# A change to a kernel

A Trainium2 kernel in Tile for eight cores. Each change is traced through the code before it is run; then its result is given, and at the end why.

## The inputs

From the reference program:

~~~python
D_MODEL = 1024
BATCH = 1
SEQ = 1024
DEPTH = 1
CHUNK = 64
D_MIX = D_MODEL
D_A = D_MIX // 2
H_A = 4
C_A = D_A // H_A
MIX_BLOCK = 128
D_B = D_MIX - D_A
HEAD_DIM = 64
H_B = D_B // HEAD_DIM
KV_B = 2
GQA = H_B // KV_B
WINDOW = 128
WIN_CHUNKS = WINDOW // CHUNK
N_BUCKETS = 32
MAX_DISTANCE = 128
IN_WIDTH = 2 * D_A + D_B + 2 * KV_B * HEAD_DIM
D_FF = -(-8 * D_MODEL // (3 * 256)) * 256
EPS = 1e-6
NEG = -1e30
kernel_name = "hybrid_sgu_swa_sink_t5_trunk"
_drawn_inputs = setup_float32
def setup_float32(seed: int = 0) -> dict:
    key = jax.random.key(0)
    ks = jax.random.split(key, 18)
    f32 = jnp.float32
    nrm = lambda k, shape, s: jax.random.normal(k, shape, f32) * s
    return {
        "x": nrm(ks[0], (BATCH, SEQ, D_MODEL), 1.0),
        "mix_norm_g": 1.0 + nrm(ks[1], (DEPTH, D_MODEL), 0.05),
        "w_in": nrm(ks[2], (DEPTH, D_MODEL, IN_WIDTH), D_MODEL ** -0.5),
        "sgu_ln_g": 1.0 + nrm(ks[3], (DEPTH, D_A), 0.05),
        "sgu_ln_b": nrm(ks[4], (DEPTH, D_A), 0.02),
        "sgu_w": nrm(ks[5], (DEPTH, H_A, MIX_BLOCK, MIX_BLOCK), MIX_BLOCK ** -0.5),
        "sgu_b": 1.0 + nrm(ks[6], (DEPTH, H_A, MIX_BLOCK), 0.1),
        "sinks": nrm(ks[7], (DEPTH, H_B), 0.5),
        "rel_bias": nrm(ks[8], (N_BUCKETS, H_B), 0.5),
        "group_norm_g": 1.0 + nrm(ks[9], (DEPTH, D_MIX), 0.05),
        "w_out": nrm(ks[10], (DEPTH, D_MIX, D_MODEL), D_MIX ** -0.5),
        "ffn_norm_g": 1.0 + nrm(ks[11], (DEPTH, D_MODEL), 0.05),
        "w_gate": nrm(ks[12], (DEPTH, D_MODEL, D_FF), D_MODEL ** -0.5),
        "w_up": nrm(ks[13], (DEPTH, D_MODEL, D_FF), D_MODEL ** -0.5),
        "w_down": nrm(ks[14], (DEPTH, D_FF, D_MODEL), D_FF ** -0.5),
        "final_norm_g": 1.0 + nrm(ks[15], (D_MODEL,), 0.05),
    }
def setup_float32(seed=0):
    import zlib
    import numpy as np
    out = dict(_drawn_inputs(seed))
    spreads = {}
    factors = {'sgu_ln_g': 11.454, 'sgu_ln_b': 27.865, 'sinks': 46.696, 'sgu_b': 3.105}
    for name, (base, spread) in spreads.items():
        noise = np.random.default_rng([zlib.crc32(name.encode()), seed]).standard_normal(out[name].shape)
        drawn = base * np.exp(spread * noise) if base else spread * noise
        out[name] = __import__('jax').numpy.asarray(drawn.astype(out[name].dtype))
    for name, factor in factors.items():
        out[name] = (out[name] * factor).astype(out[name].dtype)
    return out
def setup_inputs():
    return {k: jnp.asarray(v).astype(jnp.bfloat16) for k, v in setup_float32(0).items()}
~~~

## The kernel

This version passes the check below.

~~~python
import math
import ml_dtypes
import numpy as np
from concourse import bass, mybir
from concourse.libnrt import PhysicalAddress, get_dma_mask_from_physical, logical_to_physical_core_id
BF = mybir.dt.bfloat16
F32 = mybir.dt.float32
POOL = mybir.EngineType.Pool
ACTF = mybir.ActivationFunctionType
ALU = mybir.AluOpType
AX = mybir.AxisListType
EPS = 1e-6
NF = 11
def input_shard_spec():
    return {
        "w_gate": (None, None, "hbm"),
        "w_up": (None, None, "hbm"),
    }
def core_of(arm, rank):
    log = arm.logical - arm.logical % 8 + rank
    pa = PhysicalAddress.from_phys(logical_to_physical_core_id(log, arm.node_id_4), arm.node_id_4)
    return pa, get_dma_mask_from_physical(arm.pa.phys, pa.phys)
def bucket(rel):
    n = abs(rel)
    if n < 8:
        v = n
    else:
        v = 8 + int(np.float32(np.log(np.float32(n) / np.float32(8))) / np.float32(math.log(16)) * np.float32(8))
        v = min(v, 15)
    return v + (16 if rel > 0 else 0)
def tables():
    bf = ml_dtypes.bfloat16
    tab = np.zeros((128, 448), np.float32)
    tab[:, 0:128] = np.eye(128)
    for q in range(128):
        tab[63 - q % 64, 128 + q] = 1.0
    tab[64, 128:192] = 1.0
    for s in range(191):
        tab[bucket(s - 127), 256 + s] = 8.0
    mask = np.zeros((8, 8, 128), np.float32)
    mask[0, :, :64] = -1e30
    blocks = np.zeros((4, 512), np.float32)
    for h in range(4):
        blocks[h, h * 128:(h + 1) * 128] = 1.0
    return {k: np.ascontiguousarray(v.astype(bf)) for k, v in
            dict(const=tab, mask=mask.reshape(8, 1024), blocks=blocks).items()}
def kernel(tc, ins, outs):
    nc = tc.nc
    out = outs[0]
    groups = [list(range(8))]
    tab = {k: nc.inline_tensor(v, name="tab_" + k) for k, v in tables().items()}
    pid = nc.partition_id()
    h = nc.snap(pid % 2)
    prev = (pid + 7) % 8
    with (
        tc.sbuf_pool(name="sb", bufs=1) as sb,
        tc.psum_pool(name="acc", bufs=6) as pacc,
        tc.psum_pool(name="ptr", bufs=2) as ptr,
        tc.tile_pool(name="dr", bufs=1, space=bass.MemoryType.DRAM) as dr,
    ):
        def S(name, shape, dt=BF, tag=None):
            return sb.tile(shape, dt, name=name, tag=tag or name)
        def acc(name, shape=(128, 512), dt=F32):
            return pacc.tile(list(shape), dt, name=name, tag="acc")
        def trp(name, shape):
            return ptr.tile(list(shape), BF, name=name, tag="tr")
        wz = S("wz", [128, 512])
        nc.vector.memset(wz[:], 0.0)
        eps_t = S("eps_t", [128, 1], F32)
        nc.vector.memset(eps_t[:], EPS)
        x = ins["x"][0]
        win = ins["w_in"][0].rearrange("(k p) c -> p k c", p=128)
        const = S("const", [128, 448])
        nc.scalar.dma_start(out=const[:], in_=tab["const"][:, :])
        ident = const[:, 0:128]
        flip = const[0:65, 128:256]
        onehot = const[0:32, 256:448]
        rb = S("rb", [32, 8])
        nc.scalar.dma_start(out=rb[:], in_=ins["rel_bias"][:, :])
        vec = S("vec", [24, 128])
        nc.scalar.dma_start(out=vec[0:8, :], in_=ins["mix_norm_g"][0].rearrange("(a b) -> a b", b=128))
        nc.scalar.dma_start(out=vec[8:16, :], in_=ins["group_norm_g"][0].rearrange("(a b) -> a b", b=128))
        nc.scalar.dma_start(out=vec[16:24, :], in_=ins["ffn_norm_g"][0].rearrange("(a b) -> a b", b=128))
        lnr = S("lnr", [1, 2, 512])
        nc.gpsimd.dma_start(out=lnr[:, 0, :], in_=ins["sgu_ln_g"][0:1, :])
        nc.gpsimd.dma_start(out=lnr[:, 1, :], in_=ins["sgu_ln_b"][0:1, :])
        sbt = S("sbt", [4, 128])
        nc.gpsimd.dma_start(out=sbt[:], in_=ins["sgu_b"][0])
        blocks = S("blocks", [4, 512])
        nc.gpsimd.dma_start(out=blocks[:], in_=tab["blocks"][:, :])
        warm = S("warm", [128, 1], F32)
        nc.scalar.activation(warm[:], eps_t[:], ACTF.Sqrt)
        xo = S("xo", [128, 1024])
        nc.sync.dma_start(out=xo[:], in_=x[bass.ds(pid * 128, 128), :])
        xh = S("xh", [64, 1024])
        nc.sync.dma_start(out=xh[:], in_=x[bass.ds(prev * 128 + 64, 64), :])
        wkv = S("wkv", [128, 8, 256])
        nc.sync.dma_start(out=wkv[:, 0:4, :], in_=win[:, 0:4, 1536:1792])
        nc.sync.dma_start(out=wkv[:, 4:8, :], in_=win[:, 4:8, 1536:1792])
        wq = S("wq", [128, 8, 512])
        nc.sync.dma_start(out=wq[:, :, 0:256], in_=win[:, :, 1024:1280])
        nc.sync.dma_start(out=wq[:, :, 256:512], in_=win[:, :, 1280:1536])
        biasu = S("biasu", [65, 8, 128])
        tsb = S("tsb", [8, 192])
        td = dr.tile([8, 192], BF, name="td")
        wva = S("wva", [128, 8, 512])
        wone = S("wone", [1, 128])
        nc.vector.memset(wone[:], 1.0)
        def spin(n, name):
            t = acc(name)
            for _ in range(n):
                nc.tensor.matmul(t[:], wz[:, 0:128], wz[:], start=True, stop=True)
        spin(3, "spin0")
        tps = acc("tps", [8, 192])
        nc.tensor.matmul(tps[:], rb[:], onehot, start=True, stop=True)
        nc.vector.tensor_copy(tsb[:], tps[:])
        nc.gpsimd.dma_start(out=td[:], in_=tsb[:])
        tda = td[:]
        nc.sync.dma_start(out=biasu[0:64, :, :], in_=bass.AP(tda.tensor, tda.offset, [[1, 64], [192, 8], [1, 128]]))
        nc.sync.dma_start(out=biasu[64:65, :, :].rearrange("p a b -> p (a b)"), in_=tab["mask"][bass.ds(pid, 1), :])
        sink = S("sink", [128, 8])
        nc.sync.dma_start(out=sink[:], in_=ins["sinks"][0:1, :].to_broadcast([128, 8]))
        nc.sync.dma_start(out=wva[:, 0:4, :], in_=win[:, 0:4, 512:1024])
        nc.sync.dma_start(out=wva[:, 4:8, :], in_=win[:, 4:8, 512:1024])
        sw = S("sw", [128, 4, 128])
        nc.sync.dma_start(out=sw[:], in_=ins["sgu_w"][0].rearrange("h p q -> p h q"))
        wu = S("wu", [128, 8, 512])
        nc.sync.dma_start(out=wu[:, 0:4, :], in_=win[:, 0:4, 0:512])
        nc.sync.dma_start(out=wu[:, 4:8, :], in_=win[:, 4:8, 0:512])
        wo = S("wo", [128, 8, 1024])
        wov = ins["w_out"][0].rearrange("(k p) c -> p k c", p=128)
        nc.sync.dma_start(out=wo[:, 4:8, :], in_=wov[:, 4:8, :])
        nc.sync.dma_start(out=wo[:, 0:4, 0:512], in_=wov[:, 0:4, 0:512])
        nc.sync.dma_start(out=wo[:, 0:4, 512:1024], in_=wov[:, 0:4, 512:1024])
        wgv = ins["w_gate"][0].rearrange("(k p) c -> p k c", p=128)
        wupv = ins["w_up"][0].rearrange("(k p) c -> p k c", p=128)
        chunks = [(0, 2), (2, 4), (4, 6), (6, 8), (8, 11)]
        wg, wup = [], []
        for i, (a, b) in enumerate(chunks):
            if i < 4:
                tg = S(f"wg{i}", [128, 8, (b - a) * 128])
                tu = S(f"wup{i}", [128, 8, (b - a) * 128])
            else:
                tg = S(f"wg{i}", [128, 8, 512], tag="wq")[:, :, 0:(b - a) * 128]
                tu = S(f"wup{i}", [128, 8, 512], tag="wva")[:, :, 0:(b - a) * 128]
            wg.append(tg)
            wup.append(tu)
        def load_chunk(i):
            a, b = chunks[i]
            nc.sync.dma_start(out=wg[i][:] if i < 4 else wg[i], in_=wgv[:, :, a * 128:b * 128])
            nc.sync.dma_start(out=wup[i][:] if i < 4 else wup[i], in_=wupv[:, :, a * 128:b * 128])
        load_chunk(0)
        load_chunk(1)
        wdn = [S(f"wdn{i}", [128, NF, 512]) for i in range(2)]
        gfin = S("gfin", [128, 512])
        gfin2 = S("gfin2", [128, 256])
        def load_rest():
            for i in range(2, len(chunks)):
                load_chunk(i)
            for i in range(2):
                row = h * 1408 if i == 0 else (1 - h) * 1408
                src = ins["w_down"][0][bass.ds(row, 1408), :].rearrange("(j p) (e b c) -> p j e b c", p=128, e=2, b=2)
                for ja, jb in ((0, 6), (6, 11)):
                    for e in range(2):
                        nc.sync.dma_start(out=wdn[i][:, ja:jb, e * 256:(e + 1) * 256],
                                          in_=src[:, ja:jb, e, bass.ds(h, 1), :].squeeze(2))
            fg = ins["final_norm_g"][:].rearrange("(e b c) -> b e c", e=2, b=2)[bass.ds(h, 1)]
            for e in range(2):
                nc.sync.dma_start(out=gfin[:, e * 256:(e + 1) * 256], in_=fg[:, e].to_broadcast([128, 256]))
                nc.sync.dma_start(out=gfin2[e * 64:(e + 1) * 64, :], in_=fg[:, e].to_broadcast([64, 256]))
        gat0 = S("gat0", [128, 4, 2, 512])
        gat1 = S("gat1", [128, 4, 2, 256])
        gat2 = S("gat2", [128, 4, 2, 256])
        gst0, gst1, gst2 = [S(f"gst{i}", [128, 4, 2], F32) for i in range(3)]
        h2T = S("h2T", [128, 2, 8, 128])
        res = S("res", [128, 2, 512])
        rbc = S("rbc", [128, 2, 128], F32)
        ones = S("ones", [128, 128], F32)
        nc.gpsimd.memset(ones[:], 1.0)
        gT = S("gT", [128, NF, 256])
        gP = S("gP", [128, NF, 256])
        nc.gpsimd.memset(gat0[:].rearrange("p a b c -> p (a b c)").bitcast(F32), 1.0)
        for t in (gat1, gat2):
            nc.gpsimd.memset(t[:].rearrange("p a b c -> p (a b c)").bitcast(F32), 1.0)
        for t in (gst0, gst1, gst2):
            nc.vector.memset(t[:], 1.0)
        fold = S("fold", [128, 128], F32)
        for c in range(2):
            nc.vector.tensor_tensor(fold[:, c * 64:(c + 1) * 64], ident[:, 0:64], ident[:, 64:128], ALU.add)
        mhalf = S("mhalf", [128, 4], F32)
        nc.vector.memset(mhalf[:], -0.5)
        scr = S("scr", [128, 1024])
        def rsqrt(name, src, width=1, scale=None, parts=128):
            t = S(name + "_e", [parts, width], F32)
            nc.vector.tensor_scalar(t[:], src, scale, EPS, ALU.mult, ALU.add)
            r = S(name + "_r", [parts, width], F32)
            nc.gpsimd.tensor_tensor(r[:], t[:], mhalf[0:parts, 0:width], ALU.pow)
            return r
        def x_norm(name, src, parts):
            ss = S(name + "_ss", [parts, 1], F32)
            nc.scalar.activation(scr[0:parts, :], src, ACTF.Square, accum_out=ss[:])
            rt = S(name + "_rt", [parts, 1], F32)
            nc.scalar.activation(rt[:], ss[:], ACTF.Sqrt, bias=eps_t[0:parts, :], scale=1.0 / 1024)
            r = S(name + "_r", [parts, 1], F32)
            nc.vector.reciprocal(r[:], rt[:])
            xn = S(name + "_n", [parts, 1024])
            nc.vector.tensor_scalar(xn[:], src, r[:], None, ALU.mult)
            return xn
        with (
            tc.collective(
                replica_groups=groups,
                shared_outs=[gat0[:], gat1[:], gat2[:], gst0[:], gst1[:], gst2[:], h2T[:], rbc[:], res[:], gP[:]],
                sems=11,
            ) as cc,
            tc.manual_schedule(engines={mybir.EngineType.PE, mybir.EngineType.Activation, mybir.EngineType.DVE}),
        ):
            sem_h, sem_r, sem_g0, sem_g1, sem_g2, sem_o0, sem_o1, sem_o2, sem_s0, sem_s1, sem_s2 = cc.sems
            vps = trp("vps", [128, 24])
            nc.tensor.transpose(vps[:], vec[:], ident[0:24, 0:24])
            cols = S("cols", [128, 24], F32)
            def gcols(a, n, w):
                return cols[:, a:a + n].unsqueeze(2).to_broadcast([128, n, w])
            nc.vector.tensor_copy(cols[:], vps[:])
            lnps = [acc(f"lnps{i}") for i in range(2)]
            lngb = S("lngb", [128, 2, 512])
            for i in range(2):
                nc.tensor.matmul(lnps[i][:], wone[:], lnr[:, i, :], start=True, stop=True)
            spin(4, "spin1")
            xon = x_norm("xo", xo[:], 128)
            xhn = x_norm("xh", xh[:], 64)
            nc.scalar.activation(warm[:], eps_t[:], ACTF.Exp)
            for i in range(2):
                nc.scalar.copy(lngb[:, i, :], lnps[i][:])
            hT = S("hT", [128, 8, 192])
            for n in range(2):
                tp = trp(f"xoT{n}", [128, 4, 128])
                for k in range(4):
                    nc.tensor.transpose(tp[:, k, :], xon[:, (n * 4 + k) * 128:(n * 4 + k + 1) * 128], ident)
                nc.vector.tensor_tensor(hT[:, n * 4:n * 4 + 4, 64:192], tp[:], gcols(n * 4, 4, 128), ALU.mult)
            tph = trp("xhT", [128, 8, 64])
            for k in range(8):
                nc.tensor.transpose(tph[:, k, :], xhn[:, k * 128:(k + 1) * 128], ident[0:64, 0:64])
            nc.vector.tensor_tensor(hT[:, :, 0:64], tph[:], gcols(0, 8, 64), ALU.mult)
            vw = S("vw", [128, 2, 2, 65])
            nc.gpsimd.memset(vw[:], 1.0)
            def v_proj(c):
                vp = acc(f"vp{c}", [128, 128])
                for k in range(8):
                    nc.tensor.matmul(vp[:], hT[:, k, c * 64:c * 64 + 128], wkv[:, k, 128:256],
                                     start=(k == 0), stop=(k == 7))
                nc.scalar.copy(vw[:, c, :, 0:64], vp[:].rearrange("p (g d) -> p g d", g=2))
            v_proj(1)
            kps = acc("kps", [128, 192])
            for k in range(8):
                nc.tensor.matmul(kps[:], wkv[:, k, 0:128], hT[:, k, :], start=(k == 0), stop=(k == 7))
            kT = S("kT", [128, 2, 192])
            nc.vector.tensor_copy(kT[:, 0, :], kps[:])
            qT = S("qT", [128, 4, 128])
            def q_proj(n):
                qps = acc(f"qps{n}", [128, 2, 128])
                for t in range(2):
                    for k in range(8):
                        c0 = (n * 2 + t) * 128
                        nc.tensor.matmul(qps[:, t, :], wq[:, k, c0:c0 + 128], hT[:, k, 64:192],
                                         start=(k == 0), stop=(k == 7))
                nc.vector.tensor_copy(qT[:, n * 2:n * 2 + 2, :], qps[:])
            q_proj(0)
            ksw = acc("ksw", [128, 192])
            for c in range(2):
                nc.tensor.matmul(ksw[c * 64:(c + 1) * 64, :], ident[:, (1 - c) * 64:(2 - c) * 64], kT[:, 0, :],
                                 start=True, stop=True, skip_group_check=True)
            nc.vector.tensor_copy(kT[:, 1, :], ksw[:])
            L = [acc(f"L{r}", [128, 4, 128]) for r in range(2)]
            bview = biasu[:].rearrange("p (t r) c -> p r t c", r=2)
            sview = sink[:].rearrange("p (t r) -> p r t", r=2)
            for r in range(2):
                nc.tensor.matmul(L[r][:], flip, bview[:, r], start=True, stop=False, skip_group_check=True)
            q_proj(1)
            for r in range(2):
                ps = slice(r * 64, (r + 1) * 64)
                for t in range(4):
                    for c in range(2):
                        nc.tensor.matmul(
                            L[r][c * 64:(c + 1) * 64, t, :], qT[ps, t, c * 64:(c + 1) * 64],
                            kT[ps, (t // 2) ^ r, c * 64:c * 64 + 128],
                            start=False, stop=(t == 3), skip_group_check=True)
            v_proj(0)
            mx = S("mx", [128, 2, 4], F32)
            m = S("m", [128, 2, 4], F32)
            nm = S("nm", [128, 2, 4], F32)
            sm = S("sm", [128, 2, 4], F32)
            p = S("p", [128, 8, 128])
            es = S("es", [128, 2, 4], F32)
            for r in range(2):
                nc.vector.reduce_max(mx[:, r, :], L[r][:], axis=AX.X)
                nc.vector.scalar_tensor_tensor(m[:, r, :], mx[:, r, :], 0.125, sview[:, r, :], ALU.mult, ALU.max)
                nc.vector.tensor_scalar(nm[:, r, :], m[:, r, :], -1.0, None, ALU.mult)
                for t in range(4):
                    hd = r * 4 + t
                    nc.scalar.activation(p[:, hd, :], L[r][:, t, :], ACTF.Exp,
                                         bias=nm[:, r, t:t + 1], scale=0.125)
            nc.vector.tensor_tensor(sm[:], sview, m[:], ALU.subtract)
            nc.scalar.activation(es[:], sm[:], ACTF.Exp)
            vaps = acc("vaps")
            for k in range(8):
                nc.tensor.matmul(vaps[:], hT[:, k, 64:192], wva[:, k, :], start=(k == 0), stop=(k == 7))
            vg = S("vg", [128, 512], F32)
            nc.scalar.activation(vg[:], vaps[:], ACTF.Gelu_apprx_tanh)
            pT = S("pT", [128, 8, 128])
            for r in range(2):
                ptp = trp(f"ptp{r}", [128, 4, 128])
                for t in range(4):
                    nc.tensor.transpose(ptp[:, t, :], p[:, r * 4 + t, :], ident)
                nc.vector.tensor_copy(pT[:, r * 4:(r + 1) * 4, :], ptp[:])
            ups = acc("ups")
            swT = S("swT", [128, 4, 128])
            swp = trp("swp", [128, 4, 128])
            for k in range(4):
                nc.tensor.transpose(swp[:, k, :], sw[:, k, :], ident)
            nc.vector.tensor_copy(swT[:], swp[:])
            nc.vector.memset(swT[64:128, :, 0:64], 0.0)
            def u_proj(ka, kb):
                for k in range(ka, kb):
                    nc.tensor.matmul(ups[:], hT[:, k, 64:192], wu[:, k, :], start=(k == 0), stop=(k == 7))
            u_proj(0, 4)
            den = S("den", [128, 8], F32)
            rden = S("rden", [128, 8], F32)
            yb = S("yb", [128, 512])
            yps = [acc(f"yps{g}", [128, 4, 65]) for g in range(2)]
            for hd in range(8):
                for c in range(2):
                    nc.tensor.matmul(yps[hd // 4][c * 64:(c + 1) * 64, hd % 4, :],
                                     pT[:, (hd % 2) * 4 + hd // 2, c * 64:(c + 1) * 64],
                                     vw[:, c, hd // 4, :], start=True, stop=True, skip_group_check=True)
            u_proj(4, 8)
            def y_evac(g):
                hs = slice(g * 4, g * 4 + 4)
                nc.vector.tensor_tensor(den[:, hs].rearrange("p (t r) -> p t r", r=2),
                                        yps[g][:, :, 64].rearrange("p (t r) -> p t r", r=2),
                                        es[:].rearrange("p r t -> p t r")[:, g * 2:g * 2 + 2], ALU.add)
                nc.vector.reciprocal(rden[:, hs], den[:, hs])
                nc.vector.tensor_tensor(yb[:, g * 256:(g + 1) * 256].rearrange("p (h c) -> p h c", c=64),
                                        yps[g][:, :, 0:64], rden[:, hs].unsqueeze(2).to_broadcast([128, 4, 64]), ALU.mult)
            y_evac(0)
            st = S("st", [128, 6], F32)
            nc.vector.bn_stats(st[:], vg[:])
            mv = S("mv", [128, 2], F32)
            nc.vector.bn_aggr(mv[:], st[:])
            rln = rsqrt("ln", mv[:, 1:2], scale=1.0)
            y_evac(1)
            yT = S("yT", [128, 8, 128])
            def transpose_group(base, name, src):
                t = trp(name, [128, 4, 128])
                for k in range(4):
                    nc.tensor.transpose(t[:, k, :], src[:, k * 128:(k + 1) * 128], ident)
                nc.vector.tensor_tensor(yT[:, base:base + 4, :], t[:], gcols(8 + base, 4, 128), ALU.mult)
            def group_rstd(name, src):
                ss = S(name + "_ss", [128, 1], F32)
                nc.scalar.activation(scr[:, 0:512], src, ACTF.Square, accum_out=ss[:])
                return rsqrt(name, ss[:], scale=1.0 / 512)
            vn = S("vn", [128, 512], F32)
            nc.vector.scalar_tensor_tensor(vn[:], vg[:], mv[:, 0:1], lngb[:, 0, :], ALU.subtract, ALU.mult)
            vn3 = S("vn3", [128, 512])
            nc.vector.scalar_tensor_tensor(vn3[:], vn[:], rln[:], lngb[:, 1, :], ALU.mult, ALU.add)
            transpose_group(4, "ybT", yb)
            spin(4, "spin2")
            ug = S("ug", [128, 512], F32)
            nc.scalar.activation(ug[:], ups[:], ACTF.Gelu_apprx_tanh)
            rb_ = group_rstd("gb", yb[:])
            tmid = S("tmid", [128, 1024], F32)
            opb = [acc(f"opb{n}") for n in range(2)]
            def out_b(n):
                sl = slice(n * 512, (n + 1) * 512)
                for k in range(4, 8):
                    nc.tensor.matmul(opb[n][:], yT[:, k, :], wo[:, k, sl], start=(k == 4), stop=(k == 7))
                nc.vector.scalar_tensor_tensor(tmid[:, sl], opb[n][:], rb_[:], xo[:, sl], ALU.mult, ALU.add)
            mixp = acc("mixp")
            nc.tensor.matmul(mixp[:], sbt[:], blocks[:], start=True, stop=False, skip_group_check=True)
            for k in range(4):
                nc.tensor.matmul(mixp[:, k * 128:(k + 1) * 128], swT[:, k, :], vn3[:, k * 128:(k + 1) * 128],
                                 start=False, stop=(k == 3), skip_group_check=True)
            ya = S("ya", [128, 512])
            nc.vector.tensor_tensor(ya[:], mixp[:], ug[:], ALU.mult)
            ra_ = group_rstd("ga", ya[:])
            yat = trp("yaT", [128, 4, 128])
            for k in range(4):
                nc.tensor.transpose(yat[:, k, :], ya[:, k * 128:(k + 1) * 128], ident)
            nc.vector.tensor_tensor(yT[:, 0:4, :], yat[:], gcols(8, 4, 128), ALU.mult)
            out_b(0)
            out_b(1)
            x1b = S("x1b", [128, 1024])
            ss2 = S("ss2", [128, 2], F32)
            opa = [acc(f"opa{n}") for n in range(2)]
            tx = []
            for n in range(2):
                sl = slice(n * 512, (n + 1) * 512)
                for k in range(4):
                    nc.tensor.matmul(opa[n][:], yT[:, k, :], wo[:, k, sl], start=(k == 0), stop=(k == 3))
            for n in range(2):
                sl = slice(n * 512, (n + 1) * 512)
                nc.vector.scalar_tensor_tensor(x1b[:, sl], opa[n][:], ra_[:], tmid[:, sl], ALU.mult, ALU.add)
                nc.scalar.activation(scr[:, sl], x1b[:, sl], ACTF.Square, accum_out=ss2[:, n:n + 1])
                t = trp(f"h2T{n}", [128, 4, 128])
                for k in range(4):
                    c0 = (n * 4 + k) * 128
                    nc.tensor.transpose(t[:, k, :], x1b[:, c0:c0 + 128], ident)
                tx.append(t)
            for n in range(2):
                nc.vector.tensor_tensor(h2T[:, 0, n * 4:(n + 1) * 4, :], tx[n][:], gcols(16 + n * 4, 4, 128), ALU.mult)
            def to_partner(msgs, sem):
                for arm in tc.SwitchCoreId([POOL], n=128):
                    s = arm.logical % 2
                    pa, mask = core_of(arm, (arm.logical % 8) ^ 1)
                    for dst, src, buf in msgs(s):
                        cc.remote_dma(dst, src, remote_sem=sem, pid=pa.pnc, routing_id=pa.rid, dma_engine_mask=mask)
                    cc.wait_inc(sem, len(msgs(s)) * mask.bit_count(), acquire=[m[2] for m in msgs(s)])
            to_partner(lambda s: [(h2T[:, 1], h2T[:, 0], h2T[:, 1])], sem_h)
            s2 = S("s2", [128, 1], F32)
            nc.vector.tensor_tensor(s2[:], ss2[:, 0:1], ss2[:, 1:2], ALU.add)
            r2 = rsqrt("f", s2[:], scale=1.0 / 1024)
            diag = S("diag", [128, 128], F32)
            nc.vector.tensor_scalar(diag[:], ident, r2[:], None, ALU.mult)
            def own_scale():
                rps = acc("rps", [128, 128])
                nc.tensor.matmul(rps[:], ones[:], diag[:], start=True, stop=True)
                nc.vector.tensor_copy(rbc[:, 0, :], rps[:])
                x1v = x1b[:].rearrange("p (e b c) -> p b e c", e=2, b=2)
                resv = res[:].rearrange("p s (e c) -> p s e c", e=2)
                nc.vector.tensor_copy(resv[:, bass.ds(h, 1)].squeeze(1), x1v[:, bass.ds(h, 1)].squeeze(1))
                resp = S("resp", [128, 512])
                nc.vector.tensor_copy(resp[:].rearrange("p (e c) -> p e c", e=2), x1v[:, bass.ds(1 - h, 1)].squeeze(1))
                to_partner(lambda s: [(rbc[:, 1], rbc[:, 0], rbc[:, 1]),
                                      (res[:, s], resp[:], res[:, 1 - s])], sem_r)
                for t in wg[2:] + wup[2:] + wdn:
                    nc.vector.memset(t[0:1, 0, 0:1], 0.0)
                load_rest()
            sends = {3: (0, 4, sem_g0), 7: (4, 8, sem_g1), 10: (8, 11, sem_g2)}
            where = {f: (i, (f - a) * 128) for i, (a, b) in enumerate(chunks) for f in range(a, b)}
            gss = [S(f"gs{i}", [128, 256], F32) for i in range(3)]
            uss = [S(f"us{i}", [128, 256]) for i in range(3)]
            sgs = [S(f"sg{i}", [128, 256]) for i in range(3)]
            gus = {}
            def gate_up(f, part):
                i, c0 = where[f]
                if f not in gus:
                    gus[f] = acc(f"gu{f}", [128, 2, 2, 128])
                for j, w in enumerate((wg[i], wup[i])):
                    for k in range(8):
                        if part is None:
                            o, rhs = gus[f][:, j], h2T[:, :, k, :]
                        else:
                            o, rhs = gus[f][:, j, part, :], h2T[:, part, k, :]
                        nc.tensor.matmul(o, w[:, k, c0:c0 + 128], rhs, start=(k == 0), stop=(k == 7),
                                         skip_group_check=True)
            def activate(f):
                gu, gs, us, sg = gus[f], gss[f % 3], uss[f % 3], sgs[f % 3]
                rb2 = rbc[:].rearrange("p a b -> p (a b)")
                nc.vector.tensor_tensor(gs[:], gu[:, 0].rearrange("p a b -> p (a b)"), rb2, ALU.mult)
                nc.scalar.activation(sg[:], gs[:], ACTF.Silu)
                nc.vector.tensor_tensor(us[:], gu[:, 1].rearrange("p a b -> p (a b)"), rb2, ALU.mult)
                nc.vector.tensor_tensor(gT[:, f, bass.ds(h * 128, 128)], sg[:, 0:128], us[:, 0:128], ALU.mult)
                nc.vector.tensor_tensor(gT[:, f, bass.ds((1 - h) * 128, 128)], sg[:, 128:256], us[:, 128:256], ALU.mult)
            gate_up(0, 0)
            gate_up(1, 0)
            own_scale()
            gate_up(0, 1)
            activate(0)
            gate_up(1, 1)
            activate(1)
            for f in range(2, NF):
                gate_up(f, None)
                activate(f)
                if f in sends:
                    fa, fb, sem = sends[f]
                    for arm in tc.SwitchCoreId([POOL], n=128):
                        pa, mask = core_of(arm, (arm.logical % 8) ^ 1)
                        cc.remote_dma(gP[:, fa:fb, :], gT[:, fa:fb, :], remote_sem=sem, pid=pa.pnc,
                                      routing_id=pa.rid, dma_engine_mask=mask)
                        cc.wait_inc(sem, mask.bit_count(), acquire=[gP[:, fa:fb, :]])
            nc.scalar.activation(warm[:], eps_t[:], ACTF.Sqrt)
            def to_root(msgs):
                for arm in tc.SwitchCoreId([POOL], n=128):
                    r = arm.logical % 8
                    if r:
                        pa, mask = core_of(arm, 0)
                        for dst, src, sem in msgs:
                            cc.remote_dma(dst(r // 2, r % 2), src, remote_sem=sem,
                                          pid=pa.pnc, routing_id=pa.rid, dma_engine_mask=mask)
            def gathered(waits):
                for arm in tc.SwitchCoreId([POOL], n=128):
                    if arm.logical % 8 == 0:
                        n = 0
                        for q in range(1, 8):
                            src = core_of(arm, q)[0]
                            n += get_dma_mask_from_physical(src.phys, arm.pa.phys).bit_count()
                        for sem, msgs, buf in waits:
                            cc.wait_inc(sem, n * msgs, acquire=[buf])
            def final_rstd(name, tot):
                rt = S(name + "_rt", [128, 4], F32)
                nc.scalar.activation(rt[:], tot, ACTF.Sqrt, bias=eps_t[:], scale=1.0 / 1024)
                rf = S(name + "_rf", [128, 4], F32)
                nc.vector.reciprocal(rf[:], rt[:])
                return rf
            ss3 = S("ss3", [128, 2], F32)
            for e in range(2):
                cs = slice(e * 256, (e + 1) * 256)
                dps = acc(f"dps0{e}", [128, 256])
                nc.tensor.matmul(dps[:], ident, res[:, 0, cs], start=True, stop=False)
                for i, g in enumerate((gT, gP)):
                    for j in range(NF):
                        nc.tensor.matmul(dps[:], g[:, j, 0:128], wdn[i][:, j, cs],
                                         start=False, stop=(i == 1 and j == NF - 1))
                nc.scalar.activation(scr[:, 0:256], dps[:], ACTF.Square, accum_out=ss3[:, e:e + 1])
                nc.vector.tensor_tensor(gat0[:, 0, 0, cs], dps[:], gfin[:, cs], ALU.mult)
                if e == 0:
                    to_root([(lambda a, b: gat0[:, a, b, 0:256], gat0[:, 0, 0, 0:256], sem_o0)])
            nc.vector.tensor_tensor(gst0[:, 0, 0:1], ss3[:, 0:1], ss3[:, 1:2], ALU.add)
            to_root([(lambda a, b: gst0[:, a, b:b + 1], gst0[:, 0, 0:1], sem_s0),
                     (lambda a, b: gat0[:, a, b, 256:512], gat0[:, 0, 0, 256:512], sem_o0)])
            gathered([(sem_s0, 1, gst0[:]), (sem_o0, 2, gat0[:])])
            def finish0():
                outt = S("outt", [128, 4, 1024], tag="wo0")
                tot = S("tot0", [128, 4], F32)
                nc.vector.tensor_tensor(tot[:], gst0[:, :, 0], gst0[:, :, 1], ALU.add)
                rf = final_rstd("f0", tot[:])
                for a in range(4):
                    src = gat0[:, a].rearrange("p b (e c) -> p b e c", e=2)
                    dst = outt[:, a, :].rearrange("p (e b c) -> p b e c", e=2, b=2)
                    if a == 1:
                        nc.scalar.activation(dst, src, ACTF.Copy, scale=rf[:, a:a + 1])
                    else:
                        nc.vector.tensor_scalar(dst, src, rf[:, a:a + 1], None, ALU.mult)
                with tc.If(pid == 0):
                    for a in (0, 2, 1, 3):
                        nc.sync.dma_start(out=out[0, a * 256:a * 256 + 128, :], in_=outt[:, a, :])
            def finish1(q):
                outq = S(f"outq{q}", [128, 4, 2, 256], tag=f"outq{q}")
                fps = acc(f"fps{q}", [128, 8])
                gs = (gst1, gst2)[q]
                nc.tensor.matmul(fps[:], fold[:], gs[:].rearrange("p a b -> p (a b)"), start=True, stop=True)
                tot = S(f"tot1{q}", [128, 4], F32)
                nc.vector.reduce_sum(tot[:], fps[:].rearrange("p (a b) -> p a b", b=2), axis=AX.X)
                rf = final_rstd(f"f1{q}", tot[:])
                ga = (gat1, gat2)[q]
                for a in (3, 0, 1, 2):
                    if a == 3:
                        nc.scalar.activation(outq[:, a], ga[:, a], ACTF.Copy, scale=rf[:, a:a + 1])
                    else:
                        nc.vector.tensor_scalar(outq[:, a], ga[:, a], rf[:, a:a + 1], None, ALU.mult)
                rows = out[0].rearrange("(a s q r) (e f) -> s q e r a f", s=2, q=2, r=64, e=2)
                with tc.If(pid == 0):
                    for e in range(2):
                        nc.sync.dma_start(out=rows[1, q, e],
                                          in_=outq[e * 64:(e + 1) * 64].rearrange("p a b c -> p a (b c)"))
            for q in range(2):
                dps = acc(f"dps1{q}", [128, 256])
                for e in range(2):
                    nc.tensor.matmul(dps[e * 64:(e + 1) * 64, :], ident[:, q * 64:(q + 1) * 64],
                                     res[:, 1, e * 256:(e + 1) * 256], start=True, stop=False, skip_group_check=True)
                for i, g in enumerate((gT, gP)):
                    for j in range(NF):
                        for e in range(2):
                            nc.tensor.matmul(dps[e * 64:(e + 1) * 64, :], g[:, j, 128 + q * 64:192 + q * 64],
                                             wdn[i][:, j, e * 256:(e + 1) * 256],
                                             start=False, stop=(i == 1 and j == NF - 1), skip_group_check=True)
                sem, ssem = ((sem_o1, sem_s1), (sem_o2, sem_s2))[q]
                gs, ga = ((gst1, gat1), (gst2, gat2))[q]
                nc.scalar.activation(scr[:, 0:256], dps[:], ACTF.Square, accum_out=gs[:, 0, 0:1])
                nc.vector.tensor_tensor(ga[:, 0, 0, :], dps[:], gfin2[:], ALU.mult)
                to_root([(lambda a, b: gs[:, a, b:b + 1], gs[:, 0, 0:1], ssem),
                         (lambda a, b: ga[:, a, b, :], ga[:, 0, 0, :], sem)])
                gathered([(ssem, 1, gs[:]), (sem, 1, ga[:])])
                if q == 0:
                    finish0()
                else:
                    finish1(0)
                    finish1(1)
~~~

## The check

Each version is built for the chip and then run in the instruction-level simulator with its race detector on. The run must end, and the outputs must be finite and agree with the reference within bounds. A version can fail by a data race, a semaphore race, a deadlock, NaN or inf, wrong values, a read of memory that it has not written, or a refusal by the build. The simulator fills memory that was never written with NaN and refuses most reads of bytes that still belong to an earlier tile. Tile gives a tile its slot at its first write; tiles of one tag take their slots in the order in which the code first writes them, while other ready work may be reordered; a deadlock over slots is found when the kernel is built.

## Change 1, to the kernel above

~~~diff
--- before.py
+++ after.py
@@ -77,13 +77,12 @@
         onehot = const[0:32, 256:448]
         rb = S("rb", [32, 8])
         nc.scalar.dma_start(out=rb[:], in_=ins["rel_bias"][:, :])
-        vec = S("vec", [24, 128])
-        nc.scalar.dma_start(out=vec[0:8, :], in_=ins["mix_norm_g"][0].rearrange("(a b) -> a b", b=128))
-        nc.scalar.dma_start(out=vec[8:16, :], in_=ins["group_norm_g"][0].rearrange("(a b) -> a b", b=128))
-        nc.scalar.dma_start(out=vec[16:24, :], in_=ins["ffn_norm_g"][0].rearrange("(a b) -> a b", b=128))
         lnr = S("lnr", [1, 2, 512])
         nc.gpsimd.dma_start(out=lnr[:, 0, :], in_=ins["sgu_ln_g"][0:1, :])
         nc.gpsimd.dma_start(out=lnr[:, 1, :], in_=ins["sgu_ln_b"][0:1, :])
+        vec2 = S("vec2", [16, 128])
+        nc.gpsimd.dma_start(out=vec2[0:8, :], in_=ins["group_norm_g"][0].rearrange("(a b) -> a b", b=128))
+        nc.gpsimd.dma_start(out=vec2[8:16, :], in_=ins["ffn_norm_g"][0].rearrange("(a b) -> a b", b=128))
         sbt = S("sbt", [4, 128])
         nc.gpsimd.dma_start(out=sbt[:], in_=ins["sgu_b"][0])
         blocks = S("blocks", [4, 512])
@@ -94,12 +93,11 @@
         nc.sync.dma_start(out=xo[:], in_=x[bass.ds(pid * 128, 128), :])
         xh = S("xh", [64, 1024])
         nc.sync.dma_start(out=xh[:], in_=x[bass.ds(prev * 128 + 64, 64), :])
+        vec = S("vec", [8, 128])
+        nc.sync.dma_start(out=vec[:], in_=ins["mix_norm_g"][0].rearrange("(a b) -> a b", b=128))
         wkv = S("wkv", [128, 8, 256])
         nc.sync.dma_start(out=wkv[:, 0:4, :], in_=win[:, 0:4, 1536:1792])
         nc.sync.dma_start(out=wkv[:, 4:8, :], in_=win[:, 4:8, 1536:1792])
-        wq = S("wq", [128, 8, 512])
-        nc.sync.dma_start(out=wq[:, :, 0:256], in_=win[:, :, 1024:1280])
-        nc.sync.dma_start(out=wq[:, :, 256:512], in_=win[:, :, 1280:1536])
         biasu = S("biasu", [65, 8, 128])
         tsb = S("tsb", [8, 192])
         td = dr.tile([8, 192], BF, name="td")
@@ -114,7 +112,10 @@
         tps = acc("tps", [8, 192])
         nc.tensor.matmul(tps[:], rb[:], onehot, start=True, stop=True)
         nc.vector.tensor_copy(tsb[:], tps[:])
-        nc.gpsimd.dma_start(out=td[:], in_=tsb[:])
+        nc.sync.dma_start(out=td[:], in_=tsb[:])
+        wq = S("wq", [128, 8, 512])
+        nc.sync.dma_start(out=wq[:, :, 0:256], in_=win[:, :, 1024:1280])
+        nc.sync.dma_start(out=wq[:, :, 256:512], in_=win[:, :, 1280:1536])
         tda = td[:]
         nc.sync.dma_start(out=biasu[0:64, :, :], in_=bass.AP(tda.tensor, tda.offset, [[1, 64], [192, 8], [1, 128]]))
         nc.sync.dma_start(out=biasu[64:65, :, :].rearrange("p a b -> p (a b)"), in_=tab["mask"][bass.ds(pid, 1), :])
@@ -215,17 +216,17 @@
             tc.manual_schedule(engines={mybir.EngineType.PE, mybir.EngineType.Activation, mybir.EngineType.DVE}),
         ):
             sem_h, sem_r, sem_g0, sem_g1, sem_g2, sem_o0, sem_o1, sem_o2, sem_s0, sem_s1, sem_s2 = cc.sems
-            vps = trp("vps", [128, 24])
-            nc.tensor.transpose(vps[:], vec[:], ident[0:24, 0:24])
+            vps = trp("vps", [128, 8])
+            nc.tensor.transpose(vps[:], vec[:], ident[0:8, 0:8])
             cols = S("cols", [128, 24], F32)
             def gcols(a, n, w):
                 return cols[:, a:a + n].unsqueeze(2).to_broadcast([128, n, w])
-            nc.vector.tensor_copy(cols[:], vps[:])
+            nc.vector.tensor_copy(cols[:, 0:8], vps[:])
             lnps = [acc(f"lnps{i}") for i in range(2)]
             lngb = S("lngb", [128, 2, 512])
             for i in range(2):
                 nc.tensor.matmul(lnps[i][:], wone[:], lnr[:, i, :], start=True, stop=True)
-            spin(4, "spin1")
+            spin(2, "spin1")
             xon = x_norm("xo", xo[:], 128)
             xhn = x_norm("xh", xh[:], 64)
             nc.scalar.activation(warm[:], eps_t[:], ACTF.Exp)
@@ -313,6 +314,9 @@
                     nc.tensor.transpose(ptp[:, t, :], p[:, r * 4 + t, :], ident)
                 nc.vector.tensor_copy(pT[:, r * 4:(r + 1) * 4, :], ptp[:])
             ups = acc("ups")
+            vps2 = trp("vps2", [128, 16])
+            nc.tensor.transpose(vps2[:], vec2[:], ident[0:16, 0:16])
+            nc.vector.tensor_copy(cols[:, 8:24], vps2[:])
             swT = S("swT", [128, 4, 128])
             swp = trp("swp", [128, 4, 128])
             for k in range(4):
@@ -341,19 +345,14 @@
                 nc.vector.reciprocal(rden[:, hs], den[:, hs])
                 nc.vector.tensor_tensor(yb[:, g * 256:(g + 1) * 256].rearrange("p (h c) -> p h c", c=64),
                                         yps[g][:, :, 0:64], rden[:, hs].unsqueeze(2).to_broadcast([128, 4, 64]), ALU.mult)
-            y_evac(0)
             st = S("st", [128, 6], F32)
             nc.vector.bn_stats(st[:], vg[:])
             mv = S("mv", [128, 2], F32)
             nc.vector.bn_aggr(mv[:], st[:])
             rln = rsqrt("ln", mv[:, 1:2], scale=1.0)
+            y_evac(0)
             y_evac(1)
             yT = S("yT", [128, 8, 128])
-            def transpose_group(base, name, src):
-                t = trp(name, [128, 4, 128])
-                for k in range(4):
-                    nc.tensor.transpose(t[:, k, :], src[:, k * 128:(k + 1) * 128], ident)
-                nc.vector.tensor_tensor(yT[:, base:base + 4, :], t[:], gcols(8 + base, 4, 128), ALU.mult)
             def group_rstd(name, src):
                 ss = S(name + "_ss", [128, 1], F32)
                 nc.scalar.activation(scr[:, 0:512], src, ACTF.Square, accum_out=ss[:])
@@ -362,10 +361,13 @@
             nc.vector.scalar_tensor_tensor(vn[:], vg[:], mv[:, 0:1], lngb[:, 0, :], ALU.subtract, ALU.mult)
             vn3 = S("vn3", [128, 512])
             nc.vector.scalar_tensor_tensor(vn3[:], vn[:], rln[:], lngb[:, 1, :], ALU.mult, ALU.add)
-            transpose_group(4, "ybT", yb)
-            spin(4, "spin2")
             ug = S("ug", [128, 512], F32)
             nc.scalar.activation(ug[:], ups[:], ACTF.Gelu_apprx_tanh)
+            ybt = trp("ybT", [128, 4, 128])
+            for k in range(4):
+                nc.tensor.transpose(ybt[:, k, :], yb[:, k * 128:(k + 1) * 128], ident)
+            for k in range(4):
+                nc.scalar.activation(yT[:, 4 + k, :], ybt[:, k, :], ACTF.Copy, scale=cols[:, 12 + k:13 + k])
             rb_ = group_rstd("gb", yb[:])
             tmid = S("tmid", [128, 1024], F32)
             opb = [acc(f"opb{n}") for n in range(2)]
@@ -373,7 +375,8 @@
                 sl = slice(n * 512, (n + 1) * 512)
                 for k in range(4, 8):
                     nc.tensor.matmul(opb[n][:], yT[:, k, :], wo[:, k, sl], start=(k == 4), stop=(k == 7))
-                nc.vector.scalar_tensor_tensor(tmid[:, sl], opb[n][:], rb_[:], xo[:, sl], ALU.mult, ALU.add)
+            spin(2, "spin2")
+            out_b(0)
             mixp = acc("mixp")
             nc.tensor.matmul(mixp[:], sbt[:], blocks[:], start=True, stop=False, skip_group_check=True)
             for k in range(4):
@@ -381,13 +384,17 @@
                                  start=False, stop=(k == 3), skip_group_check=True)
             ya = S("ya", [128, 512])
             nc.vector.tensor_tensor(ya[:], mixp[:], ug[:], ALU.mult)
-            ra_ = group_rstd("ga", ya[:])
             yat = trp("yaT", [128, 4, 128])
             for k in range(4):
                 nc.tensor.transpose(yat[:, k, :], ya[:, k * 128:(k + 1) * 128], ident)
-            nc.vector.tensor_tensor(yT[:, 0:4, :], yat[:], gcols(8, 4, 128), ALU.mult)
-            out_b(0)
+            nc.vector.tensor_tensor(yT[:, 0:2, :], yat[:, 0:2], gcols(8, 2, 128), ALU.mult)
+            for k in range(2, 4):
+                nc.scalar.activation(yT[:, k, :], yat[:, k, :], ACTF.Copy, scale=cols[:, 8 + k:9 + k])
+            ra_ = group_rstd("ga", ya[:])
             out_b(1)
+            for n in range(2):
+                sl = slice(n * 512, (n + 1) * 512)
+                nc.vector.scalar_tensor_tensor(tmid[:, sl], opb[n][:], rb_[:], xo[:, sl], ALU.mult, ALU.add)
             x1b = S("x1b", [128, 1024])
             ss2 = S("ss2", [128, 2], F32)
             opa = [acc(f"opa{n}") for n in range(2)]
@@ -399,14 +406,17 @@
             for n in range(2):
                 sl = slice(n * 512, (n + 1) * 512)
                 nc.vector.scalar_tensor_tensor(x1b[:, sl], opa[n][:], ra_[:], tmid[:, sl], ALU.mult, ALU.add)
-                nc.scalar.activation(scr[:, sl], x1b[:, sl], ACTF.Square, accum_out=ss2[:, n:n + 1])
                 t = trp(f"h2T{n}", [128, 4, 128])
                 for k in range(4):
                     c0 = (n * 4 + k) * 128
                     nc.tensor.transpose(t[:, k, :], x1b[:, c0:c0 + 128], ident)
                 tx.append(t)
+            for k in range(4):
+                nc.scalar.activation(h2T[:, 0, k, :], tx[0][:, k, :], ACTF.Copy, scale=cols[:, 16 + k:17 + k])
+            nc.vector.tensor_tensor(h2T[:, 0, 4:8, :], tx[1][:], gcols(20, 4, 128), ALU.mult)
             for n in range(2):
-                nc.vector.tensor_tensor(h2T[:, 0, n * 4:(n + 1) * 4, :], tx[n][:], gcols(16 + n * 4, 4, 128), ALU.mult)
+                sl = slice(n * 512, (n + 1) * 512)
+                nc.scalar.activation(scr[:, sl], x1b[:, sl], ACTF.Square, accum_out=ss2[:, n:n + 1])
             def to_partner(msgs, sem):
                 for arm in tc.SwitchCoreId([POOL], n=128):
                     s = arm.logical % 2
~~~

### Trace

1. Hunks in order.
 - `vec` [24,128] shrinks to [8,128] on the sync queue; a new `vec2` [16,128] is loaded by gpsimd.
 - `wq` and its two loads move below the `td` write; that write moves from gpsimd to sync.
 - `vps` becomes [128,8] and fills `cols[:, 0:8]`; `spin1` drops to 2 matmuls.
 - `vps2` (tag "tr") is added before `swp` and fills `cols[:, 8:24]`.
 - `y_evac(0)` moves behind the bn statistics; `transpose_group` is removed.
 - `ybt` is evacuated by four ScalarE copies; `out_b(0)` comes before `mixp`, and the `tmid` operations come after `out_b(1)`.
 - `yat` is evacuated half by VectorE, half by ScalarE.
 - `h2T` is evacuated by ScalarE (k 0..3) and VectorE (4..7); the Squares move later.

2. Column indices. `vec2[0:8]` is group norm and `vec2[8:16]` is ffn norm, so `cols[:, 8:24]` holds group in 8..15 and ffn in 16..23. The `yb` copies use 12+k, as the old `gcols(8 + 4, ...)` did. For `yat`, VectorE uses 8 and 9, and ScalarE uses 10 and 11. `h2T` uses 16..19 and 20..23. Values agree with the old ones.

3. Is any part of `cols` read before it is written? `hT` reads only 0..7, written by the first copy. The first read of 8..23 is `scale=cols[:, 12 + k:13 + k]`, after `nc.vector.tensor_copy(cols[:, 8:24], vps2[:])` in the code; the tracked read orders ScalarE behind VectorE. Closed.

4. Tag "tr", 2 slots. Order: vps, xoT0, xoT1, xhT, ptp0, ptp1, vps2, swp, ybT, yaT, h2T0, h2T1. `vps2` needs ptp0 free; its `pT` copy precedes on VectorE. `swp` needs ptp1 free, likewise. `ybT` needs vps2, copied early. `yaT` needs swp, freed by `swT`. `h2T0` needs the four ScalarE copies of `ybT`, which precede the work that feeds `x1b`. `h2T1` needs both halves of `yaT`, which were also needed by `opa`. No cycle.

5. Tag "acc", 6 slots. The late order is vaps, ups, yps0, yps1, spin2, opb0, mixp, opb1, opa0, opa1. `opb0` now lives until `tmid`. The largest set near the end is opb0, opb1, opa0, opa1: four tiles, and spin2 has no reader. Before it, ups is released by `ug` and yps by `y_evac`, both ahead of their successors. Fits.

6. Engine order cycles? TensorE: `ybt` transposes wait for `yb`; VectorE reaches `y_evac` after the bn operations, which need only `vg`. ScalarE runs `ug`, then the `ybt` copies, then the gb Square. TensorE then runs `out_b(0)` on `yT[4:8]`, and `mixp` on `vn3`, which VectorE wrote before the gb `tensor_scalar`. VectorE `ya` waits for `mixp`; `yT[0:2]` follows the transposes; `tmid` waits for `opb1`, which depends only on `yT[4:8]`. `x1b` precedes both `h2T` transposes, and ScalarE reaches its `h2T` copies without needing a later VectorE result. `s2` waits for the later Squares. No cycle.

7. Bank conflict on `yat`: VectorE reads `yat[:, 0:2]` and ScalarE reads `yat[:, 2:4]`, one bank. The Trainium skill's PSUM page says even two reads collide there. Tile serializes any two engines on one bank of a tensor, so an order exists. `tx[0]` and `tx[1]` are different tiles and banks. Closed.

8. `td` is now written and read on sync. Does queue order stand in for completion? The Trainium skill's DMA page says it does not. The read `bass.AP(tda.tensor, tda.offset, ...)` names the tile's tensor, so it is a tracked read after write, and Tile supplies the semaphore on the DMA's completion. The write waits for `tsb`, which needs `rb`, `const` and `tps`; none of those waits for a later sync load. Closed.

9. Operand legality: ScalarE reads bf16 PSUM and writes bf16 SBUF, with an fp32 [128,1] scale pointer: allowed. The `vec2` transpose uses a 16×16 identity and writes 16 bf16 elements per partition, an even count. Closed.

10. SBUF space. Does the split cost memory? `vec` was 256 bytes per partition whatever its row count, and stays 256; `vec2` adds 256. Large tags first, in bytes per partition, before the change:
 - wz 1024, const 896, vec 256, lnr 2048, sbt 256, blocks 1024: 5504.
 - xo, xh 4096; wkv 4096; wq 8192; biasu 2048; tsb 384; wva 8192; wone 256; sw 1024; wu 8192; wo 16384: 58368.
 - eight wg/wup 32768; wdn 22528; gfin, gfin2 1536: 115200.
 - gat0..2 16384; h2T 4096; res 2048; rbc 1024; ones 512; gT, gP 11264; fold 512; scr 2048: 153088.
 - xo_n, xh_n 4096; lngb 2048; hT 3072; vw 520; kT 768; qT 1024; p 2048; vg 2048; pT 2048; swT 1024: 171784.
 - yb 1024; yT 2048; vn 2048; vn3 1024; ug 2048; tmid 4096; ya 1024; x1b 2048; diag 512; resp 1024: 188680.
 - gs 3072; us 1536; sg 1536; outt (own tag "wo0") 8192; outq 8192: 211208.

11. Small tags, each padded to 32 bytes: eps_t, warm, rb, sink (4 units); gst (3); mhalf (1); the two x_norm triples (6); cols (3); mx, m, nm, sm, es (5); den, rden (2); st, mv (2); ln, gb, ga, f scalars (10); ss2, s2, ss3 (3); tot0 and f0 (3); tot10, tot11 (2); f10, f11 (4). That is 48 units, 1536 bytes; vw's padding to 544 adds 24. Total before: 212768.

12. The limit: the Trainium skill's SBUF page gives 224 KiB active less 16 KiB of descriptor scratch, 229376 − 16384 = 212992. The passing kernel fits with 224 bytes over. After the change: 212768 + 256 = 213024, which is 32 bytes too many. Does any removed tile give space back? `transpose_group` held only a PSUM tile; no other SBUF tag disappears or shrinks per partition, and moving `wq` leaves its tag's size alone. The overflow stands, if padding is 32 bytes per partition and the limit is exactly 208 KiB; without padding the sum would fit.

13. Weighing. Ordering, slots, banks and indices close. The space total crosses the limit by one padded unit, and allocation is settled at build time, before any run. The forecast is a build refusal for lack of SBUF, with doubt left by the narrow margin; if it fits, the riskiest access is the shared `yat` bank, which tracking closes.

Verdict before the run: the build refuses it (chance of passing: 33 in 100).

### Result

The version was refused by the build.

~~~text
ValueError: Not enough space for pool "sb" with 208.03125 kb per partition, max_allocated=0 in MemoryType.SB. There was 207.8740234375 kb per partition left
Pool allocated at kernel.py:70
~~~

## Trying a fix

Steps 10 to 12 found it: the requested 208.03125 kb is their 213024 bytes. The 207.8740234375 kb left is 212863, so `vec2` leaves pool "sb" 161 bytes short. `vn3` can take the 2048-byte slot of `lnr`, dead after the `lnps` matmuls, which saves 1024 bytes.

~~~diff
--- before.py
+++ after.py
@@ -360,5 +360,5 @@
             vn = S("vn", [128, 512], F32)
             nc.vector.scalar_tensor_tensor(vn[:], vg[:], mv[:, 0:1], lngb[:, 0, :], ALU.subtract, ALU.mult)
-            vn3 = S("vn3", [128, 512])
+            vn3 = S("vn3", [128, 512], tag="lnr")
             nc.vector.scalar_tensor_tensor(vn3[:], vn[:], rln[:], lngb[:, 1, :], ALU.mult, ALU.add)
             ug = S("ug", [128, 512], F32)
~~~

The pool falls from 213024 to 212000 bytes, 863 below the space left. The new dependency makes the first write of `vn3` on VectorE wait for the two early `lnps` matmuls, which `lngb`, and so `vn`, already requires; no slot cycle arises. `lnr` is written first in code and read nowhere later. The remaining risk is a fault in the reordered work that the refusal hid, but the trace found no race or cycle there. Chance of passing: 90 in 100.

The patched version passed the check.

The run confirms that the pool fits and that the check finds no second fault; the patched version was not run on a chip. For the check, the patch cures the fault: it frees the space and keeps the whole change. It gives up no overlap, since `vn3` already waited for both `lnps` matmuls through `lngb`: `vn` reads only `lngb[:, 0, :]` and so requires only the first, and `vn3` itself reads `lngb[:, 1, :]`, which requires the second. Giving `resp` the slot of `ya`, also 1024 bytes and dead by then, would free as much; that variant was not run.

## Why change 1 failed

The deciding rule comes from `S`, where `tag=tag or name` with `bufs=1` gives every tile without a shared tag a slot of its own. A slot costs its row on all partitions, so cutting `vec` to fewer partitions returned nothing to pay for the second tile. Before the change, a margin of 95 bytes protected these lines, less than any further 256-byte slot.

On a chip. The build refuses this version, so no program exists and nothing reaches a chip.

The trace in hindsight. The forecast of a build refusal was right. Steps 10 to 12 decided it: their total after the change is the size that the build asked for, which bears out the 32-byte padding.

Step 12 is false as to the limit, which it takes as "229376 − 16384 = 212992". So "fits with 224 bytes over" should be 95, and "32 bytes too many" should be 161. Step 13's "by one padded unit" falls with it. The 129 bytes missing from 208 KiB are not explained by the printed code. The open doubt about the narrow margin is settled.

To carry over. When a change to a kernel with a nearly full SBUF pool adds or splits a tile under its own tag, add up every tag's bytes per partition; fewer partitions give nothing back, and the space left can be slightly below 208 KiB.
